# A change to a kernel

A Trainium2 kernel in raw Bass. Each change is traced through the code before it is run; then its result is given, and at the end why.

## The inputs

From the reference program:

~~~python
D_MODEL = 1024
BATCH = 1
SEQ = 256
DEPTH = 2
GRID_W = 64
CTX_LEN = 256
EPS = 1e-6
ROPE_BASE = 10000.0
MLA_HEADS = 8
MLA_Q_RANK = D_MODEL // 4
MLA_KV_RANK = D_MODEL // 8
MLA_NOPE = 64
MLA_ROPE = 32
MLA_V = 64
MLA_IN = MLA_Q_RANK + MLA_KV_RANK + MLA_ROPE
MLA_SCALE = (MLA_NOPE + MLA_ROPE) ** -0.5
Q_BLOCK = 128
CONV_DIM = D_MODEL // 2
CONV_WIDTH = 3
EVEN_IN = MLA_IN + 3 * CONV_DIM
EVEN_MIX = MLA_HEADS * MLA_V + CONV_DIM
ML_HEADS = 4
ML_DQK = D_MODEL // 8
ML_DV = D_MODEL // 4
ML_CHUNK = 64
ML_QKVG = ML_HEADS * (2 * ML_DQK + ML_DV) + 4 * ML_HEADS
ML_MIX = ML_HEADS * ML_DV
ODD_IN = ML_QKVG + ML_MIX
F_BIAS = 3.0
PEER_HEADS = 8
PEER_NKEYS = 128
PEER_N = PEER_NKEYS * PEER_NKEYS
PEER_DKEY = 256
PEER_DHALF = PEER_DKEY // 2
PEER_TOPK = 16
PEER_BLOCK = 128
PLE_DIM = 256
D_FF = 2816
NORM_EPS = 1e-6
NEG_INF = -1e30
NUM_BUCKETS = 32
MAX_DISTANCE = 128
A_HEADS = 4
A_HEAD_DIM = 64
A_QBLOCK = 128
B_HEADS = 8
B_GROUPS = 2
B_REP = B_HEADS // B_GROUPS
def setup_inputs(seed=0):
    out = dict(first_inputs(seed))
    for name, value in second_inputs(seed + 1).items():
        if name != "x":
            out[name + "_2"] = value
    return out
def setup_inputs(seed=0):
    import zlib
    import numpy as np
    out = dict(_drawn_inputs(seed))
    spreads = {}
    factors = {'norm1_g': 2.951,
     'norm2_g': 15.647,
     'mla_q_norm': 8.0,
     'mla_kv_norm': 8.0,
     'mlstm_head_g': 64.0,
     'diff_subln_2': 2.725,
     'nsa_cmp_pos_2': 2.758,
     'swa_sinks_2': 8.0}
    for name, (base, spread) in spreads.items():
        noise = np.random.default_rng([zlib.crc32(name.encode()), seed]).standard_normal(out[name].shape)
        drawn = base * np.exp(spread * noise) if base else spread * noise
        out[name] = jnp.asarray(drawn.astype(out[name].dtype))
    for name, factor in factors.items():
        out[name] = (out[name] * factor).astype(out[name].dtype)
    return out
~~~

## The kernel

This version passes the check below. Parts that the changes do not touch are left out, as marked.

~~~python
import math
from contextlib import ExitStack, contextmanager
import numpy as np
import concourse.bass as bass
from concourse import mybir
F32 = mybir.dt.float32
U32 = mybir.dt.uint32
F32R = mybir.dt.float32r
ALU = mybir.AluOpType
ACT = mybir.ActivationFunctionType
X_AXIS = mybir.AxisListType.X
P = 128
# ... lines 13 to 18 left out
PARTS = 4
PART = TILE // 2
EPS = 1e-6
NEG = -1e30
MLA_HEADS, MLA_NOPE, MLA_ROPE, MLA_V = 8, 64, 32, 64
MLA_SCALE = (MLA_NOPE + MLA_ROPE) ** -0.5
ML_HEADS, ML_DV = 4, 256
ML_SCALE = 128 ** -0.5
PH, NKEYS, TOPK = 8, 128, 16
# ... lines 28 to 30 left out
N_BIAS = 20
# ... lines 32 to 55 left out
    for columns in (COLS, COLS2):
        at = 0
# ... lines 58 to 65 left out
class Weights:
    def __init__(self, nc, w_tiles, peer_tiles):
        self.sources = {"w": w_tiles, "peer": peer_tiles}
        self.ring = nc.alloc_sbuf_tensor("weight_ring", [P, RING, TILE], F32)
        self.hi = nc.alloc_sbuf_tensor("weight_hi", [P, PARTS, PART], F32R)
        self.lo = nc.alloc_sbuf_tensor("weight_lo", [P, PARTS, PART], F32R)
        self.arrived = [nc.alloc_semaphore("tile_arrived%d" % i) for i in range(RING)]
        self.hi_done = nc.alloc_semaphore("parts_hi_done")
# ... lines 74 to 77 left out
        self.tiles = []
        for name, n, source in self.plan:
            self.tiles += [(source, bases[name] + i) for i in range(n)]
        self.at = 0
# ... lines 82 to 85 left out
        first = self.at
# ... lines 87 to 102 left out
    def write_hi(self, act, part):
        if part < 2 * len(self.tiles):
            g = part // 2
            act.wait_ge(self.arrived[g % RING], 16 * (g // RING + 1))
            act.activation(self.hi[:, part % PARTS, :], self.ring[:, g % RING, (part % 2) * PART:(part % 2 + 1) * PART],
                           ACT.Copy).then_inc(self.hi_done, 1)
    def write_lo(self, dve, part):
        if part < 2 * len(self.tiles):
            g = part // 2
            dve.wait_ge(self.hi_done, part + 1)
            dve.tensor_tensor(self.lo[:, part % PARTS, :], self.ring[:, g % RING, (part % 2) * PART:(part % 2 + 1) * PART],
                              self.hi[:, part % PARTS, :].bitcast(F32), ALU.subtract).then_inc(self.lo_done, 1)
# ... lines 115 to 127 left out
        last = pe.matmul(out, lhsT, rhs, start=start and i == 0, stop=stop and i == len(passes) - 1, **more)
# ... lines 129 to 136 left out
    def sb(self, name, shape, dt=F32):
        return self.ctx.enter_context(self.nc.sbuf_tensor("%s_%s" % (self.name, name), shape, dt))
    def ps(self, name, shape):
        return self.ctx.enter_context(self.nc.psum_tensor("%s_%s" % (self.name, name), shape, F32))
# ... lines 141 to 149 left out
class Chain:
    def __init__(self, eng, sem):
        self.eng, self.sem, self.n = eng, sem, 0
    def __call__(self, ins):
        self.n += 1
        ins.then_inc(self.sem, 1)
# ... lines 156 to 170 left out
def products(nc, W, name, first, n_tiles, jobs, evacuate, who, prepare=None, const_load=None,
             evacuated_out=None, banks=4):
    with stage(nc, name) as S:
        acc = S.ps("acc", [P, banks, 512])
        job_done = S.sem("job_done")
        evacuated = S.sem("evacuated")
# ... lines 177 to 192 left out
        def _(sync):
            if const_load is not None:
                for dst, src in const_load:
                    sync.dma_start(dst, src).then_inc(const_in, 16)
            W.feed(sync, first, n_tiles)
        @block.tensor
        def _(pe):
            seen = None
            for c, j in enumerate(jobs):
                if c >= banks:
                    pe.wait_ge(evacuated, c - banks + 1)
# ... lines 204 to 212 left out
        def read_out(eng, chain, part):
            for c, j in enumerate(jobs):
                if j.part == part:
                    eng.wait_ge(*ready[c])
                    evacuate(eng, chain, c, acc[:, c % banks, :]).then_inc(evacuated, 1)
# ... lines 218 to 265 left out
def split_stage(nc, name, src, hi, lo, load=None, pieces=4):
    n = src.shape[1] // pieces
    with stage(nc, name) as S:
        hi_done, loaded = S.sem("hi_done"), S.sem("loaded")
        block = S.block()
        if load is not None:
            @block.sync
            def _(sync):
                sync.dma_start(src, load).then_inc(loaded, 16)
        @block.scalar
        def _(act):
            if load is not None:
                act.wait_ge(loaded, 16)
            for i in range(pieces):
                act.activation(hi[:, i * n:(i + 1) * n], src[:, i * n:(i + 1) * n], ACT.Copy).then_inc(hi_done, 1)
# ... lines 281 to 288 left out
def norm(nc, name, src, dst, K, N, ones, scale, groups=1, post=1.0, shift=None, mul=None, ranges=None, pair=None):
    ranges = ranges or [(0, N, 0)]
    n_chunks = K * groups
    with stage(nc, name) as S:
# ... lines 293 to 295 left out
        total = S.ps("total", [P, groups, N])
        squared, summed, meaned, rooted, ordered, scaled, multiplied, hi_done = (
            S.sem(n) for n in ("squared", "summed", "meaned", "rooted", "ordered", "scaled", "multiplied", "hi_done"))
# ... lines 299 to 302 left out
        def _(act):
            for c in range(n_chunks):
                act.activation(sq[:, c, :], src(c), ACT.Square).then_inc(squared, 1)
            act.wait_ge(meaned, 1)
            act.activation(root[:, :, :], root[:, :, :], ACT.Sqrt).then_inc(rooted, 1)
            if pair is not None:
                for c in range(n_chunks):
                    act.wait_ge(valued, c + 1)
                    for lo, hi, s in ranges:
                        if shift is not None:
                            last = act.activation(pair(c)[0][:, lo:hi], value(c)[:, lo:hi], ACT.Identity, bias=shift(c, s))
                        else:
                            last = act.activation(pair(c)[0][:, lo:hi], value(c)[:, lo:hi], ACT.Copy)
                    last.then_inc(hi_done, 1)
        @block.tensor
        def _(pe):
            for c in range(n_chunks):
                pe.wait_ge(squared, c + 1)
                last = pe.matmul(total[:, c // K, :], ones, sq[:, c, :], start=(c % K == 0), stop=(c % K == K - 1))
            last.then_inc(summed, 1)
        @block.vector
        def _(dve):
            chain = Chain(dve, ordered)
            dve.wait_ge(summed, 1)
            dve.tensor_scalar(root[:, :, :], total[:, :, :], 1.0 / (K * P * post * post), EPS / (post * post),
                              ALU.mult, ALU.add).then_inc(meaned, 1)
            dve.wait_ge(rooted, 1)
            chain(dve.reciprocal(rstd[:, :, :], root[:, :, :]))
            for c in range(n_chunks):
                for lo, hi, s in ranges:
                    last = dve.scalar_tensor_tensor(out=value(c)[:, lo:hi], in0=src(c)[:, lo:hi], scalar=scale(c, s),
                                                    in1=rstd[:, c // K, lo:hi], op0=ALU.mult, op1=ALU.mult)
                last.then_inc(scaled, 1)
            if mul is not None:
                for c in range(n_chunks):
                    dve.wait_ge(scaled, c + 1)
                    dve.tensor_tensor(value(c), value(c), mul(c), ALU.mult).then_inc(multiplied, 1)
            if pair is not None:
                for c in range(n_chunks):
                    dve.wait_ge(hi_done, c + 1)
                    for lo, hi, s in ranges:
                        out, high = pair(c)[1][:, lo:hi], pair(c)[0][:, lo:hi].bitcast(F32)
                        if shift is not None:
                            dve.scalar_tensor_tensor(out=out, in0=value(c)[:, lo:hi], scalar=shift(c, s), in1=high,
                                                     op0=ALU.add, op1=ALU.subtract)
                        else:
                            dve.tensor_tensor(out, value(c)[:, lo:hi], high, ALU.subtract)
class Unit:
    def __init__(self, q, k, v, nk, scale, bias=None, sink=None, weight=None, end=True, first=True, out=None):
        self.q, self.k, self.v, self.nk, self.scale = q, k, v, nk, scale
        self.bias, self.sink, self.weight = bias, sink, weight
        self.first, self.end, self.out = first, end, out
# ... lines 355 to 460 stand in the diff
    for c in range(FC):
        if c + 1 < FC:
            order += [("gate", c + 1), ("up", c + 1)]
        order.append(("down", c))
    end = {key: 2 * (first + i) + 2 for i, key in enumerate(order)}
    with stage(nc, seg) as S:
        acc = S.ps("acc", [P, KD, T])
        gu = S.ps("gu", [P, 2, 2, 512])
        silu = S.sb("silu", [P, 2, T])
        hid = S.sb("hid", [P, T])
        hid_hi = S.sb("hid_hi", [P, 2, T], F32R)
        hid_lo = S.sb("hid_lo", [P, 2, T], F32R)
        silu_done, hidden, ordered = S.sem("silu_done"), S.sem("hidden"), S.sem("ordered")
        block = S.block()
        @block.sync
        def _(sync):
            W.feed(sync, first, 3 * FC)
        @block.tensor
        def _(pe):
            for kind, c in order:
                for part in (end[kind, c] - 2, end[kind, c] - 1):
                    W.wait(pe, part)
                    if kind == "down" and part % 2 == 0:
                        pe.wait_ge(hidden, c + 1)
                    if kind == "gate" and c >= 2 and part % 2 == 0:
                        pe.wait_ge(hidden, c - 1)
                    for i in range(4):
                        n = 4 * (part % 2) + i
# ... lines 489 to 497 left out
        def _(act):
            for kind, c in order:
                for part in (end[kind, c] - 2, end[kind, c] - 1):
# ... lines 501 to 506 left out
        def _(dve):
            chain = Chain(dve, ordered)
            for kind, c in order:
                for part in (end[kind, c] - 2, end[kind, c] - 1):
                    W.next_lo(dve, part)
                if kind == "up":
                    dve.wait_ge(W.used, end[kind, c])
                    dve.wait_ge(silu_done, c + 1)
                    chain(dve.tensor_tensor(hid[:, :], silu[:, c % 2, :], gu[:, c % 2, 1, 0:T], ALU.mult))
                    if c >= 2:
                        dve.wait_ge(W.used, end["down", c - 2])
# ... lines 518 to 525 left out
def peer_topk(nc, name, scores, route, const):
    ident, iota16 = const[:, 0:P], const[:, 3 * P:3 * P + 16]
    HC = PH * TOPK
    with stage(nc, name) as S:
# ... lines 530 to 540 left out
        total = S.sb("total", [P, PH])
        chosen = S.sb("chosen", [P, 2, 3, HC])
        turned = S.ps("turned", [P, 2, 512])
        ordered, exp_in, exped, ready, transposed = (
            S.sem(n) for n in ("ordered", "exp_in", "exped", "ready", "transposed"))
        block = S.block()
        @block.vector
        def _(dve):
            chain = Chain(dve, ordered)
            for tt in range(2):
# ... lines 551 to 599 left out
                dve.wait_ge(exped, tt + 1)
                chain(dve.tensor_reduce(total[:, :], g, X_AXIS, ALU.add))
                chain(dve.reciprocal(total[:, :], total[:, :]))
                dve.tensor_tensor(g, g, total[:, :].unsqueeze(2).to_broadcast([P, PH, TOPK]), ALU.mult).then_inc(ready, 1)
                dve.wait_ge(ready, tt + 1)
        @block.scalar
        def _(act):
            for tt in range(2):
                act.wait_ge(exp_in, tt + 1)
                act.activation(chosen[:, tt, 2, :], chosen[:, tt, 2, :], ACT.Exp).then_inc(exped, 1)
# ... lines 610 to 620 left out
GROUP = 4
def peer_spread(nc, name, route, G, const):
    iota = const[:, 2 * P:3 * P]
    steps = T // GROUP
    with stage(nc, name) as S:
        cur = S.sb("cur", [P, 2, 3, GROUP])
        first = S.sb("first", [P, 2, GROUP, P])
# ... lines 628 to 632 left out
        def _(act):
            for b in range(2):
                act.activation(cur[:, b, :, :], route[:, :, b * GROUP:(b + 1) * GROUP], ACT.Copy).then_inc(picked, 1)
            def store(at, b, done):
                act.wait_ge(multiplied, done)
                act.activation(G[:, :, bass.ds(at, GROUP)], product[:, b, :, :].rearrange("p t j -> p j t"),
                               ACT.Copy).then_inc(stored, 1)
            with act.Fori(0, steps // 2 - 1) as i:
                for b in range(2):
                    store(i * (2 * GROUP) + b * GROUP, b, i * 2 + (b + 1))
                    act.activation(cur[:, b, :, :], route[:, :, bass.ds(i * (2 * GROUP) + (b + 2) * GROUP, GROUP)],
                                   ACT.Copy).then_inc(picked, 1)
# ... lines 645 to 664 left out
def peer_scores(nc, name, q, keys, scores):
    with stage(nc, name) as S:
        acc = S.ps("acc", [P, 4, 512])
        multiplied, evacuated = S.sem("multiplied"), S.sem("evacuated")
# ... lines 669 to 671 left out
        def _(pe):
            for n, (tt, quad) in enumerate(jobs):
                if n >= 4:
                    pe.wait_ge(evacuated, n - 3)
# ... lines 676 to 681 left out
        def _(act):
            for n, (tt, quad) in enumerate(jobs):
                act.wait_ge(multiplied, n + 1)
                act.activation(scores[:, tt, 4 * quad:4 * quad + 4, :].rearrange("p a k -> p (a k)"), acc[:, n % 4, :],
                               ACT.Copy).then_inc(evacuated, 1)
def peer_experts(nc, W, seg, x, G, h, gate, work):
    first = W.take(seg)
    turns = (NKEYS - 1) // 2
    assert RING == 4 and PARTS == 4
    with stage(nc, seg) as S:
# ... lines 692 to 755 left out
        def _(act):
            def next_parts(pos, i):
                slot = (first + pos + 2) % RING
                act.wait_ge(W.arrived[slot], i * 16 + 16 * ((first + pos + 2) // RING + 1))
                for half in range(2):
                    act.wait_ge(W.used, parts_used(pos, i) - 1 + half)
                    act.activation(W.hi[:, (2 * (first + pos) + half) % PARTS, :],
                                   W.ring[:, slot, half * PART:(half + 1) * PART], ACT.Copy).then_inc(W.hi_done, 1)
# ... lines 764 to 779 left out
        def _(dve):
            def next_parts(pos, i):
                slot = (first + pos + 2) % RING
                for half in range(2):
                    b = (2 * (first + pos) + half) % PARTS
                    dve.wait_ge(W.hi_done, parts_used(pos, i) + 3 + half)
                    dve.tensor_tensor(W.lo[:, b, :], W.ring[:, slot, half * PART:(half + 1) * PART],
                                      W.hi[:, b, :].bitcast(F32), ALU.subtract).then_inc(W.lo_done, 1)
            def weigh(b, j, count):
                dve.wait_ge(gelued, count)
                dve.tensor_tensor(work[:, 2, :], work[:, b, :], G[:, bass.ds(j, 1), :].rearrange("p o t -> p (o t)"),
                                  ALU.mult).then_inc(weighed, 1)
# ... lines 792 to 815 left out
def peer(nc, W, layer, stream, h, scale, shift, gate, const, dram):
    name = "peer%d%d" % (layer, stream)
    with nc.sbuf_tensor(name + "_xh", [P, KD, T], F32R) as x_hi, nc.sbuf_tensor(name + "_xl", [P, KD, T], F32R) as x_lo, \
            nc.sbuf_tensor(name + "_route", [P, 3, T], F32) as route:
# ... lines 820 to 822 left out
        with nc.sbuf_tensor(name + "_s", [P, 2, 2 * PH, NKEYS], F32) as scores:
            with nc.sbuf_tensor(name + "_q", [P, 2 * PH, T], F32) as q, \
                    nc.sbuf_tensor(name + "_keys", [P, 2 * PH, NKEYS], F32) as keys:
# ... lines 826 to 831 left out
        with nc.sbuf_tensor(name + "_G", [P, NKEYS, T], F32) as G:
            peer_spread(nc, name + "g", route, G, const)
            peer_experts(nc, W, "experts%d" % layer, x, G, h, gate, route)
def even_mixer(nc, W, h, modulation, scales, cols, const, rope_dram):
    TT = 2 * T
    ones, ident = const[:, P:2 * P], const[:, 0:P]
    streams = [(0, T, LAT), (T, TT, CTX)]
    with ExitStack() as ctx:
        def sb(name, shape):
            return ctx.enter_context(nc.sbuf_tensor("even_" + name, shape, F32))
        mix = sb("mix", [P, KD, TT])
        with ExitStack() as inner:
# ... lines 844 to 849 left out
            with nc.sbuf_tensor("even_xh", [P, KD, TT], F32R) as x_hi, nc.sbuf_tensor("even_xl", [P, KD, TT], F32R) as x_lo:
# ... lines 851 to 855 left out
                with nc.sbuf_tensor("even_c", [P, TT], F32) as c_gate, nc.sbuf_tensor("even_z", [P, 2, T + 2], F32) as z, \
                        nc.sbuf_tensor("even_y", [P, 2, T], F32) as y, nc.sbuf_tensor("even_t", [P, TT], F32) as turn:
                    def prepare(dve, chain):
                        chain(dve.memset(z[:, :, :], 0.0))
                    def evacuate(dve, chain, c, ps):
# ... lines 861 to 884 left out
                        return dve.tensor_tensor(mix[:, 4 + j, :].rearrange("p (s t) -> p s t", s=2), two, y[:, :, :],
                                                 ALU.mult)
# ... lines 887 to 892 left out
            q = tmp_sb("q", [P, MLA_HEADS, TT])
            k = tmp_sb("k", [P, MLA_HEADS, TT])
            v = tmp_sb("v", [P, 4, 512])
            q_hi, q_lo = (tmp_sb("q_" + n, [P, 2, TT], F32R) for n in ("hi", "lo"))
            kv_hi, kv_lo = (tmp_sb("kv_" + n, [P, TT], F32R) for n in ("hi", "lo"))
            at = col_at("q_norm")
            norm(nc, "even_qn", lambda c: pq[:, c, :], None, 2, TT, ones,
                 lambda c, s: cols[:, at + c:at + c + 1], pair=split_pair(q_hi, q_lo))
            at_kv = col_at("kv_norm")
            norm(nc, "even_kvn", lambda c: pkv[:, :], None, 1, TT, ones,
                 lambda c, s: cols[:, at_kv:at_kv + 1], pair=lambda c: (kv_hi[:, :], kv_lo[:, :]))
            first = W.take("uq")
            with nc.sbuf_tensor("even_t2", [P, 2, TT], F32) as turn:
                def rotate(dve, chain, c, ps):
                    chain(dve.tensor_tensor(turn[64:96, c % 2, :], ps[96:128, :], rope[96:128, :], ALU.mult))
                    chain(dve.tensor_tensor(q[64:96, c, :], ps[64:96, :], rope[64:96, :], ALU.mult))
                    dve.tensor_copy(q[0:64, c, :], ps[0:64, :])
                    return dve.tensor_tensor(q[64:96, c, :], q[64:96, c, :], turn[64:96, c % 2, :], ALU.add)
                products(nc, W, "even_uq", first, 2, column_jobs(W, first, MLA_HEADS, 2, TT, split_pair(q_hi, q_lo)),
                         rotate, "vector")
            first = W.take("ukv")
            jobs = [Job([((0, TT), 2 * first, W.stationary(2 * first, j * P, (kv_hi[:, :], kv_lo[:, :])), True, True)])
                    for j in range(MLA_HEADS // 2)]
            for tt in range(4):
                tok = slice(tt * P, (tt + 1) * P)
                jobs.append(Job([((0, 512), 2 * first + 1, W.moving(2 * first + 1, (kv_hi[:, tok], kv_lo[:, tok])),
                                  True, True)]))
            def keys_values(dve, chain, c, ps):
                if c >= MLA_HEADS // 2:
                    return dve.tensor_copy(v[:, c - MLA_HEADS // 2, :], ps)
                for head in (2 * c, 2 * c + 1):
                    dve.tensor_copy(k[64:96, head, :], kr[64:96, :])
                dve.tensor_copy(k[0:64, 2 * c, :], ps[0:64, :])
# ... lines 926 to 933 stand in the diff
                        lambda b, head=head, lo=lo: v[:, lo + b, (head // 2) * P:(head // 2 + 1) * P],
                        (4 - lo) * P, MLA_SCALE,
                        out=(64 * (head % 2), 64 * (head % 2) + 64,
                             mix[64 * (head % 2):64 * (head % 2) + 64, head // 2, tt * P:(tt + 1) * P])))
            attention(nc, "mla", units, ident)
        first = W.take("even_out")
        def residual(dve, chain, c, ps):
            for lo, hi, s in streams:
                last = dve.scalar_tensor_tensor(out=h[:, c, lo:hi], in0=ps[:, lo:hi], scalar=modulation[:, 0, 16 + c, s:s + 1],
                                                in1=h[:, c, lo:hi], op0=ALU.mult, op1=ALU.add)
            return last
        with nc.sbuf_tensor("mix_hi", [P, KD, TT], F32R) as mix_hi, nc.sbuf_tensor("mix_lo", [P, KD, TT], F32R) as mix_lo:
            split_stage(nc, "mix", *(b[:, :, :].rearrange("p k t -> p (k t)") for b in (mix, mix_hi, mix_lo)))
            products(nc, W, "even_out", first, 8, column_jobs(W, first, 8, KD, TT, split_pair(mix_hi, mix_lo)),
                     residual, "vector")
def mlstm(nc, name, gx, q, k, v, out, const, sel_dram, mask_dram):
    TT = 2 * T
    ident = const[:, 0:P]
    with stage(nc, name) as S:
        F = S.sb("F", [P, TT])
        r = S.sb("r", [P, TT])
        M = S.sb("M", [P, TT])
        neg_m = S.sb("neg_m", [P, TT])
        sel = S.sb("sel", [P, ML_HEADS, P])
        mask = S.sb("mask", [P, 2, 2, T])
        colM = S.sb("colM", [P, 2, P])
        guard = S.sb("guard", [P, 2, P])
        s_sb = S.sb("scores", [P, TT])
# ... lines 962 to 965 left out
        raw = S.ps("raw", [P, TT])
        row = S.ps("row", [P, 2, TT])
        turned = S.ps("turned", [P, 2, 512])
        o = S.ps("o", [P, 2, 512])
        (loaded, rows_ready, cols_done, guarded, scored, scores_out, row_done, shifted, exped, masked, combined,
         transposed, copied, summed, evacuated, ordered, cols_out) = (
            S.sem(n) for n in ("loaded", "rows_ready", "cols_done", "guarded", "scored", "scores_out", "row_done",
                               "shifted", "exped", "masked", "combined", "transposed", "copied", "summed",
                               "evacuated", "ordered", "cols_out"))
        steps = [(head, tt) for head in range(ML_HEADS) for tt in range(2)]
# ... lines 976 to 982 left out
        def _(pool):
            pool.wait_ge(loaded, 32)
            for n, (head, tt) in enumerate(steps):
                for d in range(2):
                    pool.wait_ge(exped, 2 * n + d + 1)
                    pool.tensor_tensor(w[:, d, 0:T], w[:, d, 0:T], mask[:, d, tt, :], ALU.mult).then_inc(masked, 1)
        @block.vector
        def _(dve):
# ... lines 991 to 994 left out
            for d, lane in enumerate(lanes):
                src = slice(64 * d, 64 * d + 4)
# ... lines 997 to 1010 left out
            dve.scalar_tensor_tensor(out=neg_m[:, :], in0=F[:, :], scalar=-1.0, in1=M[:, :],
                                     op0=ALU.mult, op1=ALU.subtract).then_inc(rows_ready, 1)
            dve.wait_ge(cols_done, 1)
            dve.tensor_copy(colM[:, :, :], turned[:, 0, 0:2 * P].rearrange("p (a b) -> p a b", a=2)).then_inc(cols_out, 1)
            dve.wait_ge(cols_out, 1)
            dve.wait_ge(guarded, 1)
            for n, (head, tt) in enumerate(steps):
                for d in range(2):
# ... lines 1019 to 1022 left out
                    dve.tensor_scalar(w[:, d, :], row[:, d, :], colM[:, tt, lane:lane + 1], 0.0,
                                      ALU.subtract, ALU.min).then_inc(shifted, 1)
# ... lines 1025 to 1036 left out
                dve.scalar_tensor_tensor(out=sc[:, 1, :], in0=sc[:, 1, :], scalar=den[:, 1, 1:2], in1=sc[:, 0, :],
                                         op0=ALU.mult, op1=ALU.add).then_inc(combined, 1)
        @block.tensor
        def _(pe):
# ... lines 1041 to 1046 left out
            def score(n):
                head, tt = steps[n]
                if n:
                    pe.wait_ge(scores_out, n)
                pe.matmul(raw[:, :], q[:, head, tt * P:(tt + 1) * P], k[:, head, :], start=True, stop=True).then_inc(scored, 1)
                for d, lane in enumerate(lanes):
                    if n:
                        pe.wait_ge(shifted, 2 * (n - 1) + d + 1)
# ... lines 1055 to 1057 left out
            for n, (head, tt) in enumerate(steps):
# ... lines 1059 to 1064 left out
                if n >= 2:
                    pe.wait_ge(copied, n - 1)
# ... lines 1067 to 1069 left out
                pe.wait_ge(copied, n + 1)
                if n >= 2:
                    pe.wait_ge(evacuated, n - 1)
# ... lines 1073 to 1077 left out
                last.then_inc(summed, 1)
        @block.scalar
        def _(act):
            act.wait_ge(cols_done, 1)
            act.activation(guard[:, :, :], turned[:, 1, 0:2 * P].rearrange("p (a b) -> p a b", a=2),
                           ACT.Exp).then_inc(guarded, 1)
            for n, (head, tt) in enumerate(steps):
                act.wait_ge(scored, n + 1)
                if n:
                    act.wait_ge(combined, n)
                act.activation(s_sb[:, :], raw[:, :], ACT.Copy, scale=ML_SCALE).then_inc(scores_out, 1)
                for d in range(2):
                    act.wait_ge(shifted, 2 * n + d + 1)
                    act.activation(w[:, d, :], w[:, d, :], ACT.Exp).then_inc(exped, 1)
                act.wait_ge(transposed, n + 1)
                if n:
                    act.wait_ge(summed, n)
                act.activation(scT[:, :, :].rearrange("p b t -> p (b t)"), turned[:, n % 2, :], ACT.Copy).then_inc(copied, 1)
                act.wait_ge(summed, n + 1)
                act.activation(out[:, 2 * head:2 * head + 2, tt * P:(tt + 1) * P],
                               o[:, n % 2, 0:2 * P].rearrange("p (c t) -> p c t", c=2), ACT.Copy).then_inc(evacuated, 1)
def log_forget(nc, name, gx):
    with stage(nc, name) as S:
        e = S.sb("e", [P, 2 * T])
        mn = S.sb("mn", [P, 2 * T])
        exped, plus, ln_done = S.sem("exped"), S.sem("plus"), S.sem("ln_done")
# ... lines 1104 to 1106 left out
        def _(act):
            chain = Chain(act, a_ordered)
            chain(act.activation(e[:, :], gx[:, :], ACT.Abs))
            act.activation(e[:, :], e[:, :], ACT.Exp, scale=-1.0).then_inc(exped, 1)
# ... lines 1111 to 1113 left out
        def _(dve):
            dve.wait_ge(exped, 1)
            dve.tensor_scalar(mn[:, :], gx[:, :], 0.0, None, ALU.min)
            dve.tensor_scalar(e[:, :], e[:, :], 1.0, None, ALU.add).then_inc(plus, 1)
# ... lines 1118 to 1121 left out
def odd_mixer(nc, W, h, modulation, scales, cols, const, sel_dram, mask_dram):
    TT = 2 * T
    ones = const[:, P:2 * P]
    with ExitStack() as ctx:
        def sb(name, shape):
            return ctx.enter_context(nc.sbuf_tensor("odd_" + name, shape, F32))
# ... lines 1128 to 1166 left out
        first = W.take("odd_out")
# ... lines 1168 to 1171 left out
def modulation_stage(nc, W, h, modulation, scales, cols, const, dram):
    first = W.take("mod")
    blocks = 24
    with stage(nc, "mod") as S:
# ... lines 1176 to 1180 left out
        row = S.sb("row", [2, 2, 512])
        acc = S.ps("acc", [P, 2, 512])
        turned = S.ps("turned", [P, 2 * 96])
# ... lines 1184 to 1191 left out
        def _(act):
# ... lines 1193 to 1200 left out
            for b in range(blocks):
# ... lines 1202 to 1205 left out
                act.activation(row[:, b % 2, :], acc[0:2, b % 2, :], ACT.Copy).then_inc(row_out, 1)
# ... lines 1207 to 1231 left out
        def _(dve):
# ... lines 1233 to 1249 left out
            for layer in range(2):
                for n in range(2):
                    at = col_at("norm%d" % (n + 1)) + 8 * layer
                    for s in range(2):
                        lo = 8 + 24 * n
# ... lines 1255 to 1257 left out
def bias_stage(nc, bias, cmp_bias, neg_lam, cols, dram):
    PER = 16
    with stage(nc, "bias") as S:
# ... lines 1261 to 1265 left out
        loaded, cols_loaded, filled, copied, ordered, dotted, exped = (
            S.sem(n) for n in ("loaded", "cols_loaded", "filled", "copied", "ordered", "dotted", "exped"))
# ... lines 1268 to 1276 left out
        def _(pe):
            pe.wait_ge(loaded, 48)
            for r in range(rounds + 2):
                if r >= 4:
                    pe.wait_ge(copied, r - 3)
# ... lines 1282 to 1287 left out
        def _(act):
            for r in range(rounds):
                act.wait_ge(filled, r + 1)
                act.activation(bias[:, :, r * PER:(r + 1) * PER],
                               acc[:, r % 4, 0:PER * N_BIAS].rearrange("p (c h) -> p h c", h=N_BIAS),
                               ACT.Copy).then_inc(copied, 1)
            act.wait_ge(ordered, 1)
            for tt in range(2):
                act.wait_ge(filled, rounds + tt + 1)
                act.activation(cmp_bias[:, tt, :, 0:N_CMP],
                               acc[:, (rounds + tt) % 4, 0:N_CMP * N_BIAS].rearrange("p (c h) -> p h c", h=N_BIAS)
                               [:, B_HEAD0:B_HEAD0 + 8, :], ACT.Copy).then_inc(copied, 1)
# ... lines 1300 to 1317 left out
def compress_stage(nc, W, layer, X, kc, vc, const):
    first = W.take("cmp%d" % layer)
    N = 3 * 16
    hid_hi_name = "cmp%d_hid" % layer
    with nc.sbuf_tensor(hid_hi_name, [P, 4, 2 * 16], F32) as hid, \
            nc.sbuf_tensor(hid_hi_name + "h", [P, 4, 2 * 16], F32R) as hid_hi, \
            nc.sbuf_tensor(hid_hi_name + "l", [P, 4, 2 * 16], F32R) as hid_lo, \
            nc.sbuf_tensor(hid_hi_name + "p", [P, 4], F32) as pos_sum:
# ... lines 1326 to 1334 left out
        with stage(nc, "cmp1") as S:
# ... lines 1336 to 1362 left out
            def _(act):
# ... lines 1364 to 1366 left out
                for i in range(4):
                    last = act.activation(hid[:, i, :], acc[:, i, 0:2 * 16], ACT.Gelu_apprx_tanh,
                                          bias=pos_sum[:, i:i + 1])
# ... lines 1370 to 1372 left out
        with stage(nc, "cmp2") as S:
            acc = S.ps("acc", [P, 2, 512])
            turned = S.ps("turned", [P, 2, P])
# ... lines 1376 to 1415 left out
def small_gates(nc, name, rows, gates, cmp_gates, valid, X, pos):
    with stage(nc, name) as S:
# ... lines 1418 to 1423 left out
        def _(dve):
# ... lines 1425 to 1430 left out
            by = gates[:, :, :].rearrange("p t (h b) -> p t h b", b=3)
            dve.tensor_scalar(cmp_gates[:, 0, :], by[:, 0, :, 0], valid, None, ALU.mult)
            dve.tensor_copy(cmp_gates[:, 1, :], by[:, 1, :, 0])
def causal_units(q, k, v, bias, tt, **more):
    nk = P * (tt + 1)
    return Unit(q[:, tt * P:(tt + 1) * P], k[:, 0:nk], v, nk, 64 ** -0.5, bias=bias[:, 2 * P - nk:2 * P], **more)
def second_layer(nc, W, layer, h, bias, cmp_bias, neg_lam, cols, const, dram):
    ones, ident = const[:, P:2 * P], const[:, 0:P]
    n = str(layer)
    def norm_to(dst, which, name):
        at = col_at("norms") + 32 * layer + 8 * which
        norm(nc, name, lambda c: h[:, c, 0:T], None, KD, T, ones, lambda c, s: cols[:, at + c:at + c + 1], pair=dst)
    with ExitStack() as ctx:
        def sb(name, shape, dt=F32):
            return ctx.enter_context(nc.sbuf_tensor("second%d_%s" % (layer, name), shape, dt))
# ... lines 1446 to 1451 left out
        with ExitStack() as inner:
# ... lines 1453 to 1455 left out
            with ExitStack() as attn:
# ... lines 1457 to 1459 left out
                X = at_sb("X", [P, 2, 3, XT])
# ... lines 1461 to 1485 left out
                units = []
                for head in range(4):
                    for tt in range(2):
                        for c in range(2):
                            half = slice(64 * c, 64 * c + 64)
                            units.append(causal_units(
                                heads[half, head, :], heads[half, 4 + head, :],
                                lambda b, head=head: av[:, b, head * P:(head + 1) * P], bias[:, head, :], tt,
                                weight=neg_lam[:, layer:layer + 1] if c else None, first=c == 0, end=c == 1,
                                out=(0, P, y[:, 0, head, tt * P:(tt + 1) * P])))
                for g in range(2):
                    half = slice(64 * g, 64 * g + 64)
                    for r in range(4):
                        head = 4 * g + r
                        for tt in range(2):
                            tok = slice(tt * P, (tt + 1) * P)
                            out = (64 * g, 64 * g + 64, y[half, 1, r, tok])
                            units.append(Unit(heads[half, 8 + r, tok], kc[half, :], lambda b, g=g: vc[:, g, :], P,
                                              64 ** -0.5, bias=cmp_bias[:, tt, head, :],
                                              weight=cmp_gates[:, tt, head:head + 1], first=True, end=False))
                            for br in (1, 2):
                                gate = gates[:, tt, 3 * head + br:3 * head + br + 1]
                                units.append(causal_units(
                                    heads[half, 8 + r, :], heads[half, 11 + br, :],
                                    lambda b, br=br: rows[:, b, (br - 1) * P:br * P], bias[:, B_HEAD0 + head, :], tt,
                                    weight=gate, first=False, end=br == 2, out=out))
                    for r in range(4):
                        head = 4 * g + r
# ... lines 1514 to 1541 left out
        first = W.take("out" + n)
# ... lines 1543 to 1554 left out
        first = W.take("ple_w" + n)
        products(nc, W, "ple_w", first, 2, column_jobs(W, first, 8, 2, T, split_pair(p_hi, p_lo)),
                 lambda act, chain, c, ps: act.activation(pw[:, c, :], ps[:, 0:T], ACT.Copy), "scalar")
        first = W.take("ple_gate" + n)
# ... lines 1559 to 1576 left out
def build(nc, dram, out, debug=None, upto=99):
# ... lines 1578 to 1582 left out
    const = nc.alloc_sbuf_tensor("const_sb", [P, N_CONST], F32)
# ... lines 1584 to 1604 left out
    at = col_at("norm_f")
    norm(nc, "norm_f", lambda c: h[:, c, 0:T], lambda c: h[:, c, 0:T], KD, T, ones, lambda c, s: cols[:, at + c:at + c + 1])
    dump("h_first", h)
    with nc.sbuf_tensor("cols2_sb", [P, N_COLS2], F32) as cols2:
        with nc.sbuf_tensor("bias_sb", [P, N_BIAS, T], F32) as bias, \
                nc.sbuf_tensor("cmp_bias", [P, 2, 8, P], F32) as cmp_bias, nc.sbuf_tensor("neg_lam", [P, 2], F32) as neg_lam:
# ... lines 1611 to 1614 left out
        with nc.sbuf_tensor("y_out", [P, KD, T], F32) as y:
# ... lines 1616 to 1621 left out
    per = KD // k
# ... lines 1623 to 1727 left out
    for name, width in COLS + COLS2:
# ... lines 1729 to 1790 left out
~~~

## The check

Each version is built for the chip and then run in the instruction-level simulator with its race detector on. The run must end, and the outputs must be finite and agree with the reference within bounds. A version can fail by a data race, a semaphore race, a deadlock, NaN or inf, wrong values, a read of memory that it has not written, or a refusal by the build. The simulator fills memory that was never written with NaN and refuses most reads of bytes that still belong to an earlier tile.

## Change 1, to the kernel above

~~~diff
--- before.py
+++ after.py
@@ -355,106 +355,121 @@
 def attention(nc, name, units, ident):
     U = len(units)
     width = max(u.nk for u in units)
+    B = 1024 // width
+    H = B // 2
+    steps = U // B
+    assert steps * B == U
     group, groups = [], 0
     for u in units:
         group.append(groups)
         groups += u.end
+    def batch(s):
+        return [(s * B + i, i, units[s * B + i]) for i in range(B)] if 0 <= s < steps else []
+    def place(i):
+        return (i % 2) * H + i // 2
     with stage(nc, name) as S:
-        raw = S.ps("raw", [P, 3, 512])
-        turned = S.ps("turned", [P, 2, 512])
+        raw = S.ps("raw", [P, 2, B, width])
+        turned = S.ps("turned", [P, B, width])
         out = S.ps("out", [P, 2, 512])
-        biased = S.sb("biased", [P, 3, width])
-        prob = S.sb("prob", [P, 3, width])
-        probT = S.sb("probT", [P, 2, width])
-        low = S.sb("low", [P, 3, 4])
+        biased = S.sb("biased", [P, 2, B, width])
+        prob = S.sb("prob", [P, 2, B, width])
+        probT = S.sb("probT", [P, 2, B, width])
+        low, total, inverse, sunk = (S.sb(n, [P, 2, B]) for n in ("low", "total", "inverse", "sunk"))
         scored, shifted, exped, normed, transposed, copied, summed, evacuated, v_ordered, a_ordered = (
             S.sem(n) for n in ("scored", "shifted", "exped", "normed", "transposed", "copied", "summed",
                                "evacuated", "v_ordered", "a_ordered"))
         block = S.block()
         @block.tensor
         def _(pe):
-            for u in range(U + 2):
-                if u < U:
-                    x = units[u]
-                    if u >= 3:
-                        pe.wait_ge(exped, u - 2)
-                    pe.matmul(raw[:, u % 3, 0:x.nk], x.q, x.k, start=True, stop=True).then_inc(scored, 1)
-                if 1 <= u <= U:
-                    w, x = u - 1, units[u - 1]
-                    pe.wait_ge(normed, w + 1)
-                    if w >= 2:
-                        pe.wait_ge(copied, w - 1)
+            for s in range(steps + 2):
+                for u, i, x in batch(s):
+                    if i == 0 and s >= 2:
+                        pe.wait_ge(exped, (s - 1) * B)
+                    last = pe.matmul(raw[:, s % 2, place(i), 0:x.nk], x.q, x.k, start=True, stop=True)
+                    if i == B - 1:
+                        last.then_inc(scored, 1)
+                for u, i, x in batch(s - 1):
+                    pe.wait_ge(normed, u + 1)
+                    if i % H == 0 and s >= 2:
+                        pe.wait_ge(copied, u - B + H)
                     for b in range(x.nk // P):
-                        last = pe.transpose(turned[:, w % 2, b * P:(b + 1) * P], prob[:, w % 3, b * P:(b + 1) * P], ident)
+                        last = pe.transpose(turned[:, i, b * P:(b + 1) * P], prob[:, (s - 1) % 2, i, b * P:(b + 1) * P], ident)
                     last.then_inc(transposed, 1)
-                if u >= 2:
-                    w, x = u - 2, units[u - 2]
-                    pe.wait_ge(copied, w + 1)
-                    if x.first and group[w] >= 2:
-                        pe.wait_ge(evacuated, group[w] - 1)
+                for u, i, x in batch(s - 2):
+                    pe.wait_ge(copied, u + 1)
+                    if x.first and group[u] >= 2:
+                        pe.wait_ge(evacuated, group[u] - 1)
                     nb = x.nk // P
                     for b in range(nb):
-                        last = pe.matmul(out[:, group[w] % 2, 0:P], x.v(b), probT[:, w % 2, b * P:(b + 1) * P],
+                        last = pe.matmul(out[:, group[u] % 2, 0:P], x.v(b), probT[:, s % 2, i, b * P:(b + 1) * P],
                                          start=(x.first and b == 0), stop=(x.end and b == nb - 1))
                     last.then_inc(summed, 1)
         @block.vector
         def _(dve):
             chain = Chain(dve, v_ordered)
-            for u in range(U + 1):
-                if u < U:
-                    x, i = units[u], u % 3
-                    dve.wait_ge(scored, u + 1)
-                    if u >= 3:
-                        dve.wait_ge(exped, u - 2)
-                    src = raw[:, i, 0:x.nk]
-                    if x.bias is not None:
-                        chain(dve.scalar_tensor_tensor(out=biased[:, i, 0:x.nk], in0=src, scalar=x.scale,
-                                                       in1=x.bias, op0=ALU.mult, op1=ALU.add))
-                        src = biased[:, i, 0:x.nk]
-                    chain(dve.tensor_reduce(low[:, i, 0:1], src, X_AXIS, ALU.max))
-                    factor = -1.0 if x.bias is not None else -x.scale
-                    if x.sink is None:
-                        dve.tensor_scalar(low[:, i, 0:1], low[:, i, 0:1], factor, None, ALU.mult).then_inc(shifted, 1)
+            for s in range(steps + 1):
+                now, b = batch(s), s % 2
+                if now:
+                    dve.wait_ge(scored, s + 1)
+                    for u, i, x in now:
+                        if x.bias is not None:
+                            last = dve.scalar_tensor_tensor(out=biased[:, b, i, 0:x.nk], in0=raw[:, b, place(i), 0:x.nk],
+                                                            scalar=x.scale, in1=x.bias, op0=ALU.mult, op1=ALU.add)
+                    if now[0][2].bias is not None:
+                        chain(last)
+                    for u, i, x in now:
+                        src = raw[:, b, place(i), 0:x.nk] if x.bias is None else biased[:, b, i, 0:x.nk]
+                        last = dve.tensor_reduce(low[:, b, i:i + 1], src, X_AXIS, ALU.max)
+                    chain(last)
+                    factor = -1.0 if now[0][2].bias is not None else -now[0][2].scale
+                    if now[0][2].sink is None:
+                        dve.tensor_scalar(low[:, b, :], low[:, b, :], factor, None, ALU.mult).then_inc(shifted, 1)
                     else:
-                        chain(dve.tensor_scalar(low[:, i, 0:1], low[:, i, 0:1], x.sink, factor, ALU.max, ALU.mult))
-                        dve.tensor_tensor(low[:, i, 3:4], x.sink, low[:, i, 0:1], ALU.add).then_inc(shifted, 1)
-                if u >= 1:
-                    w, x, i = u - 1, units[u - 1], (u - 1) % 3
-                    dve.wait_ge(exped, w + 1)
-                    if x.sink is not None:
-                        chain(dve.tensor_tensor(low[:, i, 1:2], low[:, i, 1:2], low[:, i, 3:4], ALU.add))
-                    chain(dve.reciprocal(low[:, i, 2:3], low[:, i, 1:2]))
-                    if x.weight is None:
-                        ins = dve.tensor_scalar(prob[:, i, 0:x.nk], prob[:, i, 0:x.nk], low[:, i, 2:3], None, ALU.mult)
-                    else:
-                        ins = dve.tensor_scalar(prob[:, i, 0:x.nk], prob[:, i, 0:x.nk], low[:, i, 2:3], x.weight,
-                                                ALU.mult, ALU.mult)
-                    ins.then_inc(normed, 1)
+                        for u, i, x in now:
+                            last = dve.tensor_scalar(low[:, b, i:i + 1], low[:, b, i:i + 1], x.sink, factor, ALU.max, ALU.mult)
+                        chain(last)
+                        for u, i, x in now:
+                            last = dve.tensor_tensor(sunk[:, b, i:i + 1], x.sink, low[:, b, i:i + 1], ALU.add)
+                        last.then_inc(shifted, 1)
+                before, b = batch(s - 1), (s - 1) % 2
+                if before:
+                    dve.wait_ge(exped, s * B)
+                    if before[0][2].sink is not None:
+                        chain(dve.tensor_tensor(total[:, b, :], total[:, b, :], sunk[:, b, :], ALU.add))
+                    chain(dve.reciprocal(inverse[:, b, :], total[:, b, :]))
+                    for u, i, x in before:
+                        p, by = prob[:, b, i, 0:x.nk], inverse[:, b, i:i + 1]
+                        if x.weight is None:
+                            ins = dve.tensor_scalar(p, p, by, None, ALU.mult)
+                        else:
+                            ins = dve.tensor_scalar(p, p, by, x.weight, ALU.mult, ALU.mult)
+                        ins.then_inc(normed, 1)
         @block.scalar
         def _(act):
             chain = Chain(act, a_ordered)
-            for u in range(U + 2):
-                if u < U:
-                    x, i = units[u], u % 3
-                    act.wait_ge(shifted, u + 1)
-                    if u >= 3:
-                        act.wait_ge(transposed, u - 2)
-                    src, scale = (raw[:, i, 0:x.nk], x.scale) if x.bias is None else (biased[:, i, 0:x.nk], 1.0)
-                    if x.sink is not None:
-                        chain(act.activation(low[:, i, 3:4], low[:, i, 3:4], ACT.Exp))
-                    act.activation(prob[:, i, 0:x.nk], src, ACT.Exp, bias=low[:, i, 0:1], scale=scale,
-                                   accum_out=low[:, i, 1:2]).then_inc(exped, 1)
-                if 1 <= u <= U:
-                    w, x = u - 1, units[u - 1]
-                    act.wait_ge(transposed, w + 1)
-                    if w >= 2:
-                        act.wait_ge(summed, w - 1)
-                    act.activation(probT[:, w % 2, 0:x.nk], turned[:, w % 2, 0:x.nk], ACT.Copy).then_inc(copied, 1)
-                if u >= 2 and units[u - 2].end:
-                    w = u - 2
-                    act.wait_ge(summed, w + 1)
-                    lo, hi, dst = units[w].out
-                    act.activation(dst, out[lo:hi, group[w] % 2, 0:P], ACT.Copy).then_inc(evacuated, 1)
+            for s in range(steps + 2):
+                for u, i, x in batch(s):
+                    if i == 0:
+                        act.wait_ge(shifted, s + 1)
+                        if s >= 2:
+                            act.wait_ge(transposed, (s - 1) * B)
+                        if x.sink is not None:
+                            chain(act.activation(sunk[:, s % 2, :], sunk[:, s % 2, :], ACT.Exp))
+                    src, scale = (raw[:, s % 2, place(i), 0:x.nk], x.scale) if x.bias is None else (biased[:, s % 2, i, 0:x.nk], 1.0)
+                    act.activation(prob[:, s % 2, i, 0:x.nk], src, ACT.Exp,
+                                   bias=low[:, s % 2, i:i + 1], scale=scale,
+                                   accum_out=total[:, s % 2, i:i + 1]).then_inc(exped, 1)
+                for u, i, x in batch(s - 1):
+                    if i % H == 0:
+                        act.wait_ge(transposed, u + H)
+                    if i == 0 and s >= 3:
+                        act.wait_ge(summed, (s - 2) * B)
+                    act.activation(probT[:, (s - 1) % 2, i, 0:x.nk], turned[:, i, 0:x.nk], ACT.Copy).then_inc(copied, 1)
+                for u, i, x in batch(s - 2):
+                    if x.end:
+                        act.wait_ge(summed, u + 1)
+                        lo, hi, dst = x.out
+                        act.activation(dst, out[lo:hi, group[u] % 2, 0:P], ACT.Copy).then_inc(evacuated, 1)
 def feed_forward(nc, W, seg, x, h):
     first = W.take(seg)
     order = [("gate", 0), ("up", 0)]
@@ -926,8 +941,8 @@
                 return dve.tensor_copy(k[0:64, 2 * c + 1, :], ps[64:128, :])
             products(nc, W, "even_ukv", first, 1, jobs, keys_values, "vector")
             units = []
-            for head in range(MLA_HEADS):
-                for tt in range(4):
+            for tiles in ((0, 1), (2, 3)):
+                for head, tt in ((head, tt) for head in range(MLA_HEADS) for tt in tiles):
                     lo = 0 if tt < 2 else 2
                     units.append(Unit(
                         q[0:96, head, tt * P:(tt + 1) * P], k[0:96, head, lo * P:TT],
~~~

### Trace

1. Diff by hunk.
   - Header: adds `B = 1024 // width`, `H = B // 2`, `steps`, an assert, `batch` and `place`.
   - Buffers: `raw` becomes [P,2,B,width], `turned` [P,B,width], and `biased`, `prob`, `probT` [P,2,B,width]. `low` is split into `low`, `total`, `inverse`, `sunk`.
   - PE loop: `scored` is now one increment per batch, with new waits on `exped` and `copied`, and `copied`/`evacuated` before the sums.
   - Vector loop: batched bias, max, shift and sink; `shifted` per batch, `normed` per unit.
   - Scalar loop: batched exp, copy and evacuation; `exped` and `copied` per unit.
   - `even_mixer`: unit order becomes tiles (0,1), then (2,3).

2. Shapes. MLA: nk is 512 for tt<2 and 256 otherwise, so width=512, B=2, H=1, U=32, steps=16. Second layer: `causal_units` gives nk 128 or 256, so width=256, B=4, H=2. Printed units are 16 differential plus 24 per g. The sink loop over r lies in left-out lines; with two tiles per head it gives 8 per g, so U=80 and steps=20. Whether the assert holds there rests on those unseen lines; the visible counts 16 and 24 both divide by 4.

3. PSUM. Each `raw` buffer is 1024 fp32, two 2 KiB banks, so `raw` takes 4, `turned` 2 and `out` 2: eight, exactly the memory. B=2: each unit fills a bank. B=4: places 0,1 are in one bank and 2,3 in the next. No 256-wide slice crosses a bank.

4. Can two score matmuls collide from different row tiles? Differential units alternate `half` 0:64 and 64:128 by c. The Trainium skill's PSUM page says that different row tiles writing one bank together collide. `place` gives i=0→0, 1→2, 2→1, 3→3: c=0 units (i=0,2) use the first bank, c=1 units (i=1,3) the second. Each bank sees one row tile. The compressed and selected units of one g share a half, and a change of g begins a new batch by the count above, in the other buffer. MLA uses rows 0:96 throughout. The halves of the sink units are not printed.

5. `raw` reuse. PE at s=2, i=0 waits `exped >= B`: every unit of batch 0. Exp follows `shifted`, which follows all vector reads of that batch. At s=15 for MLA it waits 28, i.e. batches 0..13. `scored` sits on the last matmul; matmuls complete in program order, so one increment covers the batch. Vector and scalar never read one raw buffer together, since exp waits `shifted >= s+1`. Closed for banks too.

6. `biased` and `low` reuse. Vector writes batch s=2 with no explicit wait on `exped` in that half, which looks bare after the old `exped` wait was removed. But iteration 1's second half waits `exped >= 1*B`, so batch 0 is finished before iteration 2 starts. For s=3 the prior wait is 2B, batch 1. Closed by `dve.wait_ge(exped, s * B)`.

7. Vector chains. Four writes to `biased`, then `chain(last)`: the queue is strict FIFO and the last instruction's completion stands behind the earlier ones. `norm` puts its increment on the last of several range writes, then waits before `mul` reads them. The reductions into `low` are chained before the scalar multiply over [P,B]. Sink case: max/mult, chain, then `sunk`, whose last write increments `shifted`. `inverse` is chained before the `by` reads.

8. Uniformity. `now[0][2]` decides bias, scale and sink for the batch. MLA has no bias and one scale. Differential units fill batches 0..3, the next 24 fill six, then sinks begin at a multiple of four. All printed second-layer units have a bias, so the factor is -1.0. `sunk` is read only where the first unit has a sink; with 8 sink units per g, all four columns are written.

9. `total`: ACT writes batch s after `shifted >= s+1`, which vector issues after its reciprocal of batch s-2. `sunk` goes through an ACT exp, chained ahead of `exped`, before vector adds it. Every column of `total` has an `accum_out` writer.

10. `prob`: ACT at s=2 waits `transposed >= B`, batch 0's transposes, which themselves followed `normed`. At the last s it waits (steps-1)*B, batch steps-2... minus nothing: units 0..(s-1)*B-1 end with batch s-2, the former occupant. Closed.

11. `turned`: it is single-buffered. B=4, s=2: PE at u=4, i=0 waits `copied >= 2`, units 0,1, sharing bank 0; at u=6 it waits 4, units 2,3. ACT at i=0 waits `transposed >= u+2`, so both writes to the bank finish before reading. B=2: u=2 waits `copied >= 1`, and ACT waits u+1. No bank has PE and ACT together.

12. `probT`: ACT at s=3 copies batch 2 into slot 0 after `summed >= B`, batch 0. PE reads slot s%2 for batch s-2, the same parity. Only `0:x.nk` is copied and nk//P blocks are read, so the 128-wide units leave no unwritten bytes read.

13. `out`: a sink batch has four groups. At i=2 PE waits for evacuation of i=0 in the same batch. Can ACT get there? ACT iteration s needs `shifted >= s+1` (scores of s are earlier on PE), then transposes of s-1, also issued earlier on PE than these sums and needing `normed` from exps of iteration s-1 and `copied` from copies of iteration s-1. `summed >= (s-2)*B` is batch s-3. ACT then evacuates i=0 on `summed >= u+1`, and PE goes on. No cycle. Three-unit groups spanning batches keep one bank open while other groups use the other parity bank.

14. Start-up and tail. PE transposes of s-1 need copies of s-2 from ACT iteration s-1, whose exps need vector iteration s-1: all earlier. At s=steps and steps+1 `batch` is empty for scores, and PE and ACT both run steps+2 while vector runs steps+1, enough for the last normalisation.

15. Space. MLA gains 8 KiB (16 to 24) plus small columns. The second layer goes from 8 to 24 KiB. Peer's G alone is 128 KiB and is not live then, and both stages fit in about 208 KiB. Reordered MLA units write disjoint `mix` slices, with groups recomputed from the list.

16. Weighing. The riskiest new access is the single `turned` buffer shared by two units per bank, closed by `pe.wait_ge(copied, u - B + H)` and `act.wait_ge(transposed, u + H)`; the row-tile hazard is closed by `place`. What remains is the left-out sink loop's count and halves. The forecast is that the version gives the right result.

Verdict before the run: it passes the check (chance of passing: 90 in 100).

### Result

The version passed the check.

## Why change 1 passed

A near version failed with a data race:

~~~text
PsumBankConflict: PSUM bank conflict (core 0): PE WRITE(attn_48_raw) and the earlier PE WRITE(attn_48_raw) both use PSUM bank 0, partitions 0-31, and nothing orders them: the earlier instruction is PE instruction #25726 and engine PE is only synchronized with PE instructions through #25725. PSUM collision: two Tensor Engine matmuls from different row tiles (stationary operands at SBUF partitions 0 and 64, tiling mode 64x128) write the same PSUM bank quadrant (partitions 0-127 and 0-127) without ordering. The PE array runs different row tiles of one tiling mode concurrently; on trn2 this is NRT error 1004 (PSUM_COLLISION) at 4 or more fp32 columns per matmul and silently wrong sums at 1-2 col [cut]
~~~

From that version to this one (the hunks that bear on the fault; 2 others are left out):

~~~diff
--- before.py
+++ after.py
@@ -366,4 +366,6 @@
     def batch(s):
         return [(s * B + i, i, units[s * B + i]) for i in range(B)] if 0 <= s < steps else []
+    def place(i):
+        return (i % 2) * H + i // 2
     with stage(nc, name) as S:
         raw = S.ps("raw", [P, 2, B, width])
@@ -384,5 +386,5 @@
                     if i == 0 and s >= 2:
                         pe.wait_ge(exped, (s - 1) * B)
-                    last = pe.matmul(raw[:, s % 2, i, 0:x.nk], x.q, x.k, start=True, stop=True)
+                    last = pe.matmul(raw[:, s % 2, place(i), 0:x.nk], x.q, x.k, start=True, stop=True)
                     if i == B - 1:
                         last.then_inc(scored, 1)
~~~

The place most likely to break is `raw` in the second layer. There `width` is 256 and `B` is 4, so two units share each 2 KiB bank. Differential units alternate `half` between partitions 0:64 and 64:128, so neighbouring score matmuls use different row tiles.

The near version wrote `raw[:, s % 2, i, 0:x.nk]`, which put units i=0 (start 0) and i=1 (start 64) in one bank with no wait between them. Its message names exactly that: two PE writes to `attn_48_raw`, bank 0, stationary operands at partitions 0 and 64, mode 64x128. The pair is likely i=0 and i=1 of a differential batch.

`place(i)` maps 0,1,2,3 to 0,2,1,3. The c=0 units then fill one bank and the c=1 units the next. The rule, in the message and in the Trainium skill's PSUM page, is that different row tiles of one tiling mode may not write one bank quadrant unordered.

Between uses of a buffer, `pe.wait_ge(exped, (s - 1) * B)` orders the writes. When g changes, at unit 48 if the left-out sink loop gives 8 units per g, a new batch starts in the other buffer. The shared `turned` bank is held by `pe.wait_ge(copied, u - B + H)` and `act.wait_ge(transposed, u + H)`.

The trace in hindsight. The forecast was right. Step 4 decided it: it worked out the row tile of each bank under `place`, which the near run's message confirms as the live hazard.

Step 10 is false in "At the last s it waits (steps-1)*B": the last s with a batch is steps-1, so the wait is (steps-2)*B, 28 for MLA. Step 13 is loose in "keep one bank open while other groups use the other parity bank": sums run in unit order, so no other group is summed while one is open, and only the evacuation of the group before it can use the other bank then.

Steps 2, 4 and 8 rested on the left-out sink loop. The pass settles that the assert holds there and that no sink unit breaks the bank rule in the simulator. Step 7 took completion order from the FIFO queue; the simulator accepts it, the chip is not run.

To carry over. When score matmuls are batched so that several outputs share one PSUM bank, list the stationary operand's start partition for each output in that bank. Without a wait or an explicit drain between them, those of one tiling mode that write one bank quadrant must all come from one row tile.
